# A change to a kernel

A Trainium2 kernel in Tile. Each change is traced through the code before it is run; then its result is given, and at the end why.

## The inputs

From the reference program:

~~~python
D_MODEL = 1024
BATCH = 1
SEQ = 512
DEPTH = 1
D_MIX = D_MODEL
D_SSM = D_MIX // 2
SSM_GROUP = 16
N_SSM_GROUPS = D_SSM // SSM_GROUP
SSM_STATE = 64
D_ATTN = D_MIX - D_SSM
HEAD_DIM = 64
N_HEADS = D_ATTN // HEAD_DIM
N_KV_HEADS = 2
KV_REP = N_HEADS // N_KV_HEADS
D_KV = N_KV_HEADS * HEAD_DIM
D_IN = D_SSM + D_ATTN + 2 * D_KV
WINDOW = 128
BLOCK = WINDOW
ROPE_THETA = 500000.0
ROPE_DIM = HEAD_DIM // 4
D_FF = ((8 * D_MODEL // 3 + 255) // 256) * 256
RES_HALF = 0.5
EPS = 1e-6
NEG_INF = -1e30
DT_MIN = 1e-3
DT_MAX = 1e-1
kernel_name = "hymba_s5_swa_sink_macaron"
F32 = jnp.float32
~~~

The reference program's inputs, by name, type and shape:

~~~text
x: float32 [1, 512, 1024]
ffn1_norm: float32 [1, 1024]
ffn1_w_gate: float32 [1, 1024, 2816]
ffn1_w_up: float32 [1, 1024, 2816]
ffn1_w_down: float32 [1, 2816, 1024]
mix_norm: float32 [1, 1024]
w_in: float32 [1, 1024, 1280]
ssm_A_re: float32 [1, 32, 64]
ssm_A_im: float32 [1, 32, 64]
ssm_log_dt: float32 [1, 32]
ssm_B_re: float32 [1, 32, 64, 16]
ssm_B_im: float32 [1, 32, 64, 16]
ssm_C_re: float32 [1, 32, 16, 64]
ssm_C_im: float32 [1, 32, 16, 64]
ssm_D: float32 [1, 512]
ssm_w_glu: float32 [1, 512, 512]
ssm_b_glu: float32 [1, 512]
attn_sinks: float32 [1, 8]
ssm_out_norm: float32 [1, 512]
attn_out_norm: float32 [1, 512]
w_out: float32 [1, 1024, 1024]
ffn2_norm: float32 [1, 1024]
ffn2_w_gate: float32 [1, 1024, 2816]
ffn2_w_up: float32 [1, 1024, 2816]
ffn2_w_down: float32 [1, 2816, 1024]
final_norm: float32 [1024]
~~~

## The kernel

This version passes the check below. Parts that the changes do not touch are left out, as marked.

~~~python
from contextlib import ExitStack
import numpy as np
import concourse.bacc as bacc
import concourse.bass as bass
import concourse.tile as tile
from concourse import mybir
from concourse.bass_utils import run_bass_kernel_spmd
F32 = mybir.dt.float32
F32R = mybir.dt.float32r
I32 = mybir.dt.int32
AF = mybir.ActivationFunctionType
ALU = mybir.AluOpType
AX = mybir.AxisListType
P = 128
D = 1024
L = 512
KT = D // P
DFF = 2816
NF = DFF // P
NG = 32
NP = NG // 2
SC = 16
T = 8
NCH = L // T
NH = 8
HD = 64
HALF = 8
EPS = 1e-6
FGROUPS = ((0, 6), (6, 12), (12, 17), (17, 22))
RND = 12582912.0
ORDER = "Y0 Q0 Q1 S0 Q2 Q3 E0 S1 Y1 T0 E1 Z0 V0 S2 T1 Z1 E2 V1 O0 S3 G0 T2 E3 O1 G1 V2 G2 T3 O2 V3 G3 O3"
PIO2 = [float.fromhex("0x1.92p+0"), float.fromhex("0x1.fb4p-12"), float.fromhex("0x1.4442d18469899p-24")]
def lay_out(inp):
    g = {n: np.asarray(a, dtype=a.dtype) for n, a in inp.items()}
    c = np.ascontiguousarray
    out = {}
    out["xT"] = c(g["x"].reshape(L, D).T.reshape(KT, P, L))
    def wtiles(w):
        k, m = w.shape
        return w.reshape(k // P, P, m // P, P).transpose(2, 1, 0, 3)
    for i in (1, 2):
        gt = wtiles(g[f"ffn{i}_w_gate"][0])
        up = wtiles(g[f"ffn{i}_w_up"][0])
        out[f"wgu{i}"] = c(np.stack([gt, up], axis=1))
        out[f"wd{i}"] = c(wtiles(g[f"ffn{i}_w_down"][0]))
    w_in = g["w_in"][0]
    out["wu"] = c(wtiles(w_in[:, :512]))
    wq = w_in[:, 512:1024].reshape(D, 2, 4, HD).transpose(0, 2, 1, 3).reshape(D, 512)
    out["wq"] = c(wq.reshape(4, 2, P, 512).transpose(0, 2, 1, 3))
    out["wkv"] = c(w_in[:, 1024:].reshape(2, 4, P, 256).transpose(0, 2, 1, 3))
    out["wglu"] = c(wtiles(g["ssm_w_glu"][0]).reshape(2, 2, P, 4, P).transpose(0, 2, 1, 3, 4).reshape(2, P, 8, P))
    wo = wtiles(g["w_out"][0]).reshape(4, 2, P, 2, 4, P)
    out["wout"] = c(wo.transpose(3, 0, 2, 1, 4, 5).reshape(2, 4, P, 8, P))
    def cols(v):
        return v.reshape(-1, P).T
    out["gains"] = c(np.concatenate(
        [cols(g["ffn1_norm"][0]), cols(g["mix_norm"][0]), cols(g["ffn2_norm"][0]), cols(g["final_norm"]),
         cols(g["ssm_out_norm"][0]), cols(g["attn_out_norm"][0]), cols(g["ssm_b_glu"][0]),
         np.tile(g["attn_sinks"][0][None, :], (P, 1))], axis=1))
    def dup(a):
        return np.tile(a.T, (2, 1))
    out["sprm"] = c(np.concatenate(
        [dup(g["ssm_A_re"][0]), dup(g["ssm_A_im"][0]), np.tile(g["ssm_log_dt"][0][None, :], (P, 1))], axis=1))
    def pairs(a):
        return a.reshape(NP, 2 * 64, SC).transpose(1, 0, 2).reshape(P, NP * SC)
    out["sB"] = c(np.concatenate([pairs(g["ssm_B_re"][0]), pairs(g["ssm_B_im"][0])], axis=1))
    cre = g["ssm_C_re"][0].transpose(2, 0, 1)
    cim = g["ssm_C_im"][0].transpose(2, 0, 1)
    out["sC"] = c(np.stack([np.concatenate([cre, cim]).reshape(P, 512),
                            np.concatenate([cim, cre]).reshape(P, 512)], axis=1))
    cbd = np.zeros((2, 2, 64, NP, 2, SC), np.float32)
    for g2 in range(2):
        cbd[0, g2, :, :, g2] = cre[:, g2::2]
        cbd[1, g2, :, :, g2] = cim[:, g2::2]
    out["sCbd"] = c(cbd.reshape(2, P, 512).transpose(1, 0, 2))
    dp = np.zeros((P, NG, SC), np.float32)
    dd = g["ssm_D"][0].reshape(NG, SC)
    for ch in range(SC):
        dp[112 + ch, :, ch] = dd[:, ch]
    out["sD"] = c(dp.reshape(P, 512))
    inv = np.float32(500000.0) ** (-np.arange(HALF, dtype=np.float32) * np.float32(2.0) / np.float32(16.0))
    ang = np.arange(L, dtype=np.float32)[:, None] * inv.astype(np.float32)[None, :]
    cs, sn = np.cos(ang.astype(np.float64)), np.sin(ang.astype(np.float64))
    tab = np.concatenate([cs, cs, -sn, sn], axis=1).astype(np.float32)
    tab = tab.reshape(4, P, 32).transpose(1, 0, 2).reshape(P, 128)
    q = np.arange(P)[:, None]
    s = np.arange(2 * P)[None, :]
    diff = q + P - s
    mask = np.where((diff >= 0) & (diff < P), 0.0, -1e30)
    sgn = np.where(np.arange(P) < 64, 1.0, -1.0)[:, None]
    out["cst"] = c(np.concatenate([np.eye(P), np.ones((P, P)), tab, mask, sgn], axis=1).astype(np.float32))
    return out
class Body:
    def __init__(self, ctx, tc, d, out):
        self.tc, self.nc, self.d, self.out = tc, tc.nc, d, out
        self.cp = ctx.enter_context(tc.tile_pool(name="cp", bufs=1))
        self.wp = ctx.enter_context(tc.tile_pool(name="wp", bufs=3))
        self.tp = ctx.enter_context(tc.tile_pool(name="tp", bufs=2))
        self.m2p = ctx.enter_context(tc.tile_pool(name="m2p", bufs=45))
        self.pp = ctx.enter_context(tc.tile_pool(name="pp", bufs=8, space=bass.MemoryType.PSUM))
        self.dp = ctx.enter_context(tc.tile_pool(name="dp", bufs=1, space=bass.MemoryType.DRAM))
    def m2(self, dt=F32, name="m2"):
        return self.m2p.tile([P, 512], dt, name=name, tag="m2")
    def ps(self, name="ps"):
        return self.pp.tile([P, 512], F32, name=name, tag="ps")
    def tiny(self, n, name, dt=F32):
        return self.tp.tile([P, n], dt, name=name)
    def weight(self, src, cols, shape=None):
        nc = self.nc
        raw = self.wp.tile([P, 1024], F32, name="wraw")[:, :cols]
        nc.sync.dma_start(raw, src)
        hi = self.wp.tile([P, 1024], F32R, name="whi")[:, :cols]
        nc.scalar.copy(hi, raw)
        lo = self.wp.tile([P, 1024], F32R, name="wlo")[:, :cols]
        nc.vector.tensor_tensor(lo, raw, hi.bitcast(F32), op=ALU.subtract)
        return hi, lo
    def mm3(self, out, wh, wl, xh, xl, start, stop):
        mm = self.nc.tensor.matmul
        mm(out, wh, xh, start=start, stop=False)
        mm(out, wh, xl, start=False, stop=False)
        mm(out, wl, xh, start=False, stop=stop)
    def split_gain(self, x, g):
        nc = self.nc
        hi = self.m2(F32R, "hi")
        nc.scalar.activation(hi, x, AF.Copy, scale=g)
        lo = self.m2(F32R, "lo")
        nc.vector.scalar_tensor_tensor(lo, x, g, hi.bitcast(F32), op0=ALU.mult, op1=ALU.subtract)
        return hi, lo
    def split(self, x):
        nc = self.nc
        hi = self.m2(F32R, "hi")
        nc.scalar.copy(hi, x)
        lo = self.m2(F32R, "lo")
        nc.vector.tensor_tensor(lo, x, hi.bitcast(F32), op=ALU.subtract)
        return hi, lo
    def rsqrt(self, v, n):
        nc = self.nc
        y = self.tiny(n, "rs_y")
        nc.vector.tensor_scalar(y.bitcast(I32), v.bitcast(I32), -0.5, 1597463007.0, op0=ALU.mult, op1=ALU.add)
        for _ in range(3):
            t = self.tiny(n, "rs_t")
            nc.vector.tensor_tensor(t, y, y, op=ALU.mult)
            u = self.tiny(n, "rs_u")
            nc.vector.scalar_tensor_tensor(u, t, -0.5, v, op0=ALU.mult, op1=ALU.mult)
            z = self.tiny(n, "rs_y")
            nc.vector.scalar_tensor_tensor(z, u, 1.5, y, op0=ALU.add, op1=ALU.mult)
            y = z
        return y
    def rstd_tok(self, pieces, dim):
        nc = self.nc
        pr = self.ps("pr")
        for tt in range(4):
            for i, s in enumerate(pieces):
                nc.tensor.matmul(pr[:, tt:tt + 1], s[:, tt * P:(tt + 1) * P], self.ones[:, 0:1],
                                 start=(i == 0), stop=(i == len(pieces) - 1))
        v = self.tiny(4, "rs_v")
        nc.vector.tensor_scalar(v, pr[:, 0:4], 1.0 / dim, EPS, op0=ALU.mult, op1=ALU.add)
        return self.rsqrt(v, 4)
    def rstd_bcast(self, rtok):
        nc = self.nc
        dg = self.m2(name="dg")
        nc.vector.tensor_tensor(dg.rearrange("p (t q) -> p t q", t=4),
                                self.ident.rearrange("p (o q) -> p o q", o=1).broadcast_to([P, 4, P]),
                                rtok.rearrange("p (t o) -> p t o", o=1).broadcast_to([P, 4, P]), op=ALU.mult)
        pr = self.ps("prb")
        nc.tensor.matmul(pr, self.ones, dg, start=True, stop=True)
        r = self.m2(name="R")
        nc.scalar.copy(r, pr)
        return r
    class SumSq:
        def __init__(self, b):
            self.b, self.acc, self.n = b, None, 0
            self.pieces = []
        def add(self, x, last=False):
            b = self.b
            sq = b.m2(name="sq")
            b.nc.scalar.activation(sq, x, AF.Square)
            if last:
                self.pieces = [self.acc, sq]
            elif self.acc is None:
                self.acc = sq
            else:
                b.nc.gpsimd.tensor_tensor(self.acc, self.acc, sq, op=ALU.add)
    def consts(self):
        nc = self.nc
        self.cst = self.cp.tile([P, 641], F32, name="cst")
        self.gains = self.cp.tile([P, 52], F32, name="gains")
        nc.scalar.dma_start(self.gains, self.d["gains"])
        self.ident = self.cst[:, 0:128]
        self.ones = self.cst[:, 128:256]
        self.rope = self.cst[:, 256:384].rearrange("p (t c) -> p t c", t=4)
        self.mask = self.cst[:, 384:640]
        self.sgn = self.cst[:, 640:641]
        gs = self.gains
        self.g_ffn1, self.g_mix, self.g_ffn2, self.g_fin = (gs[:, i * 8:i * 8 + 8] for i in range(4))
        self.g_ssm, self.g_attn, self.b_glu = (gs[:, 32 + i * 4:36 + i * 4] for i in range(3))
        self.sinks = gs[:, 44:52]
    def start(self):
        nc = self.nc
        self.x = []
        for k in range(KT):
            x = self.cp.tile([P, 512], F32, name=f"x{k}")
            nc.scalar.dma_start(x, self.d["xT"][k])
            self.x.append(x)
        nc.scalar.dma_start(self.cst, self.d["cst"])
    def prenorm(self, g):
        self.xg = []
        self.ss = self.SumSq(self)
        self.next_gain = g
    def prenorm_tile(self, m):
        g = self.next_gain
        if g is not None:
            self.xg.append(self.split_gain(self.x[m], g[:, m:m + 1]))
        self.ss.add(self.x[m], last=(m == KT - 1))
    def norm_tok(self):
        self.rtok = self.rstd_tok(self.ss.pieces, D)
    def norm_bcast(self):
        self.R = self.rstd_bcast(self.rtok)
    def ffn(self, i, next_gain, extra):
        nc = self.nc
        xg = self.xg
        wgu, wd = self.d[f"wgu{i}"], self.d[f"wd{i}"]
        def background():
            if extra:
                extra.pop(0)()
        for gi, (f0, f1) in enumerate(FGROUPS):
            acts = []
            for f in range(f0, f1):
                pair = []
                for gu in range(2):
                    wh, wl = self.weight(wgu[f, gu].rearrange("p k m -> p (k m)"), 1024)
                    ps = self.ps("gu")
                    for k in range(KT):
                        self.mm3(ps, wh[:, k * P:(k + 1) * P], wl[:, k * P:(k + 1) * P], xg[k][0], xg[k][1],
                                 k == 0, k == KT - 1)
                    pair.append(ps)
                    if f == 0:
                        (self.norm_bcast if gu else self.norm_tok)()
                    else:
                        background()
                R = self.R
                g = self.m2(name="g")
                nc.vector.tensor_tensor(g, pair[0], R, op=ALU.mult)
                s = self.m2(name="s")
                nc.scalar.activation(s, g, AF.Silu)
                u = self.m2(name="u")
                nc.vector.tensor_tensor(u, pair[1], R, op=ALU.mult)
                a = self.m2(name="a")
                nc.vector.tensor_tensor(a, s, u, op=ALU.mult)
                acts.append(self.split(a))
            last = gi == len(FGROUPS) - 1
            if last:
                self.prenorm(next_gain)
            nf = f1 - f0
            for m in range(KT):
                wh, wl = self.weight(wd[m, :, f0:f1].rearrange("p k m -> p (k m)"), nf * P)
                ps = self.ps("dn")
                for j in range(nf):
                    self.mm3(ps, wh[:, j * P:(j + 1) * P], wl[:, j * P:(j + 1) * P], acts[j][0], acts[j][1],
                             j == 0, j == nf - 1)
                nc.vector.scalar_tensor_tensor(self.x[m], ps, 0.5, self.x[m], op0=ALU.mult, op1=ALU.add)
                if last:
                    self.prenorm_tile(m)
                else:
                    background()
        while extra:
            extra.pop(0)()
    def prep_steps(self):
        nc, cp, tp, d = self.nc, self.cp, self.tp, self.d
        V, G = nc.vector, nc.gpsimd
        steps = []
        def step(f):
            steps.append(f)
            return f
        S = self
        def tt(out, a, b, op, eng=None):
            (eng or V).tensor_tensor(out, a, b, op=op)
        def ts(out, a, s1, op0, s2=None, op1=None):
            if s2 is None:
                V.tensor_scalar(out, a, s1, None, op0=op0)
            else:
                V.tensor_scalar(out, a, s1, s2, op0=op0, op1=op1)
        def stt(out, a, s, b, op0, op1):
            V.scalar_tensor_tensor(out, a, s, b, op0=op0, op1=op1)
        scr = {}
        def t32(name):
            if name not in scr:
                if scr.get("n", 16) == 16:
                    scr["tile"] = self.m2(name="scr")
                    scr["n"] = 0
                scr[name] = scr["tile"][:, scr["n"] * NG:(scr["n"] + 1) * NG]
                scr["n"] += 1
            return scr[name]
        def rint(out, a, scale):
            t = self.tiny(NG, "s_rint")
            ts(t, a, scale, ALU.mult, RND, ALU.add)
            ts(out, t, RND, ALU.subtract)
        def poly(out, r, cs, first):
            p = self.tiny(NG, "s_pl")
            ts(p, r, cs[0], ALU.mult)
            for cc in cs[1:]:
                q = self.tiny(NG, "s_pl")
                stt(q, p, cc, r, ALU.add, ALU.mult)
                p = q
            ts(out, p, first, ALU.add)
        def exp(out, x):
            xc = t32("xc")
# ... lines 308 to 326 left out
        prm = cp.tile([P, 3 * NG], F32, name="s_prm")
        are, aim, ldt = (prm[:, i * NG:(i + 1) * NG] for i in range(3))
        ar, ai, er, cs_, sn_, zr, zi = (cp.tile([P, NG], F32, name=f"s_{n}")
                                        for n in ("ar", "ai", "er", "c", "s", "zr", "zi"))
        @step
        def _():
            nc.sync.dma_start(prm, d["sprm"])
            dt = t32("dt")
            exp(dt, ldt)
            x = t32("x")
            tt(x, are, dt, ALU.mult)
            S.phi = t32("phi")
            tt(S.phi, aim, dt, ALU.mult)
            exp(er, x)
# ... lines 341 to 395 left out
        pr = {n: cp.tile([P, NP], F32, name=f"p_{n}") for n in ("ar", "ai", "er", "c", "s", "zr", "zi")}
        @step
        def _():
            for n, src in (("ar", ar), ("ai", ai), ("er", er), ("c", cs_), ("s", sn_), ("zr", zr), ("zi", zi)):
                v = src.rearrange("p (q g) -> p q g", g=2)
                for g2 in range(2):
                    V.tensor_copy(pr[n][g2 * 64:g2 * 64 + 64], v[g2 * 64:g2 * 64 + 64, :, g2])
        def big(name):
            return cp.tile([P, 4096], F32, name=name, tag="big", bufs=2)
        S.big = big
        aB = big("aB").rearrange("p (r q s c) -> p r q s c", r=2, q=NP, s=T)
        def bc(v, n):
            k = v.shape[1]
            return v.rearrange("p (q o) -> p q o", o=1).broadcast_to([P, k, n])
        def half(t, i):
            return t[:, i * 256:(i + 1) * 256].rearrange("p (q c) -> p q c", q=NP)
        @step
# ... lines 413 to 426 left out
            def f():
                arb, aib = bc(pr["ar"], SC), bc(pr["ai"], SC)
                x, y = aB[:, 0, :, s + 1], aB[:, 1, :, s + 1]
                t = S.m2(name="tB")
                t2 = S.m2(name="tB2")
                tt(half(t, 0), x, arb, ALU.mult, G)
                tt(half(t, 1), y, aib, ALU.mult, G)
                tt(aB[:, 0, :, s], half(t, 0), half(t, 1), ALU.subtract, G)
                tt(half(t2, 0), y, arb, ALU.mult, G)
                tt(half(t2, 1), x, aib, ALU.mult, G)
                tt(aB[:, 1, :, s], half(t2, 0), half(t2, 1), ALU.add, G)
# ... lines 438 to 442 left out
        def matv(r, q4):
            def f():
                ps = S.ps("tV")
                for i in range(4):
                    q = q4 * 4 + i
                    nc.tensor.transpose(ps[:, i * P:(i + 1) * P], aB[:, r, q].rearrange("p s c -> p (s c)"), S.ident)
                (nc.scalar.copy if q4 % 2 else V.tensor_copy)(S.matV[r][:, q4 * 512:(q4 + 1) * 512], ps)
            return f
# ... lines 451 to 453 left out
        dz = S.dp.tile([SC, NG, 15, SC], F32, name="dz")
# ... lines 455 to 478 left out
        def _():
            S.matC = big("matC").rearrange("p (g s c) -> p g s c", g=NG, s=T)
            pq = [S.m2(name="sC") for _ in range(2)]
            for i in range(2):
                nc.sync.dma_start(pq[i], d["sC"][:, i])
            x0, y0 = S.m2(name="X0"), S.m2(name="Y")
            ts(x0, pq[0], S.sgn, ALU.mult)
            ts(y0, pq[1], -1.0, ALU.mult)
            st["x"] = x0.rearrange("p (g c) -> p g c", c=SC)
            st["y"] = y0.rearrange("p (g c) -> p g c", c=SC)
# ... lines 489 to 508 left out
        S.rho = cp.tile([P, NP, NCH], F32, name="rho")
        S.ec = cp.tile([P, NP, NCH], F32, name="ec")
        S.es = cp.tile([P, NP, NCH], F32, name="es")
# ... lines 512 to 563 left out
    def load_matT(self):
        self.matT = self.big("matT").rearrange("p (g x) -> p g x", g=NG)
        zv = self.dz.rearrange("c g b e -> c g (b e)")
        for j in range(T):
            self.nc.sync.dma_start(self.matT[j * SC:(j + 1) * SC], zv[:, :, j * SC:(j + T) * SC])
    def mixing(self):
        nc, d = self.nc, self.d
        V, A, G, PE = nc.vector, nc.scalar, nc.gpsimd, nc.tensor
        xg = self.xg
        self.du = self.dp.tile([512, 512], F32, name="du")
# ... lines 574 to 592 left out
        rq = self.tiny(4, "rq")
        V.tensor_scalar(rq, rtok, 0.125, None, op0=ALU.mult)
        self.v = self.m2(name="v").rearrange("p (t c) -> p t c", t=4)
        self.kT = self.m2(name="kT")
        self.qT = [None] * 4
        pkv = [self.ps("pkv") for _ in range(4)]
        for c in range(2):
            wh, wl = self.weight(d["wkv"][c].rearrange("p k m -> p (k m)"), 1024)
            for kk in range(4):
                k = c * 4 + kk
                for t in range(4):
                    xs = [xg[k][i][:, t * P:(t + 1) * P] for i in range(2)]
                    wsl = slice(kk * 256, (kk + 1) * 256)
                    o = pkv[t][:, 0:256]
                    PE.matmul(o, xs[0], wh[:, wsl], start=(k == 0), stop=False)
                    PE.matmul(o, xs[0], wl[:, wsl], start=False, stop=False)
                    PE.matmul(o, xs[1], wh[:, wsl], start=False, stop=(k == KT - 1))
        ks = []
        for t in range(4):
            kt = self.tp.tile([P, 2, HD], F32, name="kt", bufs=4)
            A.activation(kt.rearrange("p h e -> p (h e)"), pkv[t][:, 0:P], AF.Copy, scale=rtok[:, t:t + 1])
            A.activation(self.v[:, t], pkv[t][:, P:2 * P], AF.Copy, scale=rtok[:, t:t + 1])
            self.apply_rope(kt, t, 2)
            ks.append(kt)
        self.ssm_state(0)
        pq = [self.ps("pq") for _ in range(4)]
        for c in range(4):
            wh, wl = self.weight(d["wq"][c].rearrange("p k m -> p (k m)"), 1024)
            for kk in range(2):
                k = c * 2 + kk
                for t in range(4):
                    xs = [xg[k][i][:, t * P:(t + 1) * P] for i in range(2)]
                    wsl = slice(kk * 512, (kk + 1) * 512)
                    PE.matmul(pq[t], xs[0], wh[:, wsl], start=(k == 0), stop=False)
                    PE.matmul(pq[t], xs[0], wl[:, wsl], start=False, stop=False)
                    PE.matmul(pq[t], xs[1], wh[:, wsl], start=False, stop=(k == KT - 1))
            if c == 0:
                self.ssm_state(1)
                self.load_matT()
            if c == 1:
                ps = self.ps("tk")
                for t in range(4):
                    PE.transpose(ps[:, t * P:(t + 1) * P], ks[t].rearrange("p h e -> p (h e)"), self.ident)
                A.copy(self.kT, ps)
        qs = []
        for t in range(4):
            q = self.m2(name="q").rearrange("p (h e) -> p h e", h=NH)
            A.activation(q.rearrange("p h e -> p (h e)"), pq[t], AF.Copy, scale=rq[:, t:t + 1])
            self.apply_rope(q, t, NH)
            qs.append(q)
        def tq(t):
            ps = self.ps("tq")
            for j in range(4):
                PE.transpose(ps[:, j * P:(j + 1) * P], qs[t][:, 2 * j:2 * j + 2].rearrange("p h e -> p (h e)"), self.ident)
            self.qT[t] = self.m2(name="qT").rearrange("p (j q) -> p j q", j=4)
            V.tensor_copy(self.qT[t].rearrange("p j q -> p (j q)"), ps)
        self.sc, self.probs = {}, {}
        self.attn = [(self.m2(F32R, "ah"), self.m2(F32R, "al")) for _ in range(4)]
        self.ss_ssm = self.SumSq(self)
        self.s2 = []
        self.y = [None] * 4
        self.ys = [None] * 4
        run = {"Q": tq, "S": self.scores, "E": self.softmax, "T": self.probs_t, "V": self.values, "O": self.attn_out,
               "Y": self.ssm_out, "Z": self.ssm_out_t, "G": self.glu}
        for step in ORDER.split():
            run[step[0]](int(step[1]))
        def half(w, m, src):
            ps = self.ps("ow")
            for k in range(4):
                c = ((m % 2) * 4 + k) * P
                self.mm3(ps, w[0][:, c:c + P], w[1][:, c:c + P], src[k][0], src[k][1], k == 0, k == 3)
            return ps
        self.prenorm(self.g_ffn2)
        for m in range(KT):
            if m % 2 == 0:
                w = self.weight(d["wout"][1, m // 2].rearrange("p k m -> p (k m)"), 1024)
            ps = half(w, m, self.attn)
            V.tensor_tensor(self.x[m], ps, self.x[m], op=ALU.add)
            if m == 2:
                rs = self.rstd_tok(self.ss_ssm.pieces, 512)
            if m == 5:
                Rs = self.rstd_bcast(rs)
        for m in range(KT):
            if m % 2 == 0:
                w = self.weight(d["wout"][0, m // 2].rearrange("p k m -> p (k m)"), 1024)
            ps = half(w, m, self.s2)
            t = self.m2(name="ot")
            V.tensor_tensor(t, ps, Rs, op=ALU.mult)
            V.tensor_tensor(self.x[m], t, self.x[m], op=ALU.add)
            self.prenorm_tile(m)
    def u_out(self, m, ps):
        u = self.m2(name="u")
        self.nc.vector.tensor_tensor(u.rearrange("p (s n) -> p s n", s=T), ps.rearrange("p (n s) -> p s n", s=T),
                                     self.R.rearrange("p (n s) -> p s n", s=T), op=ALU.mult)
        self.nc.sync.dma_start(self.du[m * P:(m + 1) * P], u)
    def u_load(self, h):
        duv = self.du.rearrange("(g c) (s n) -> s c g n", c=SC, s=T)
        U = self.cp.tile([P, 16, NCH], F32, name="U", tag="u4", bufs=2)
        for s in range(T):
            self.nc.sync.dma_start(U[s * SC:(s + 1) * SC], duv[s][:, h * 16:(h + 1) * 16])
        self.U[h] = U
    def apply_rope(self, t, tt, nh):
        V = self.nc.vector
        cc = self.rope[:, tt, 0:16].rearrange("p (o e) -> p o e", o=1).broadcast_to([P, nh, 16])
        sn = self.rope[:, tt, 16:32].rearrange("p (o e) -> p o e", o=1)
        a = self.tp.tile([P, nh, 16], F32, name="ra")
        b = self.tp.tile([P, nh, 16], F32, name="rb")
        V.tensor_tensor(a, t[:, :, 0:16], cc, op=ALU.mult)
        V.tensor_tensor(b[:, :, 0:8], t[:, :, 8:16], sn[:, :, 0:8].broadcast_to([P, nh, 8]), op=ALU.mult)
        V.tensor_tensor(b[:, :, 8:16], t[:, :, 0:8], sn[:, :, 8:16].broadcast_to([P, nh, 8]), op=ALU.mult)
        V.tensor_tensor(t[:, :, 0:16], a, b, op=ALU.add)
    def ssm_state(self, h):
        nc = self.nc
        V, G, PE = nc.vector, nc.gpsimd, nc.tensor
        U = self.U[h]
        pv = [self.ps("pv") for _ in range(2)]
        for r in range(2):
            for qq in range(8):
                q = h * 8 + qq
                for g2 in range(2):
                    PE.matmul(pv[r][g2 * 64:(g2 + 1) * 64, qq * 64:(qq + 1) * 64],
                              self.matV[r][:, q * P + g2 * 64:q * P + g2 * 64 + 64],
                              U[:, 2 * qq + g2], start=True, stop=True)
        ec, es, rho = (t[:, h * 8:(h + 1) * 8].rearrange("p q n -> p (q n)") for t in (self.ec, self.es, self.rho))
        t = [self.m2(name=f"ri{i}") for i in range(4)]
        V.tensor_tensor(t[0], pv[0], ec, op=ALU.mult)
        V.tensor_tensor(t[1], pv[1], es, op=ALU.mult)
        V.tensor_tensor(t[2], pv[1], ec, op=ALU.mult)
        V.tensor_tensor(t[3], pv[0], es, op=ALU.mult)
        zr, zi = self.m2(name="zr"), self.m2(name="zi")
        G.tensor_tensor(zr, t[0], t[1], op=ALU.add)
        G.tensor_tensor(zi, t[2], t[3], op=ALU.subtract)
        wr, wi = self.m2(name="wr"), self.m2(name="wi")
        V.tensor_tensor_scan(wr, rho, zr, 0.0, op0=ALU.mult, op1=ALU.add)
        V.tensor_tensor_scan(wi, rho, zi, 0.0, op0=ALU.mult, op1=ALU.add)
        t = [self.m2(name=f"ro{i}") for i in range(4)]
        V.tensor_tensor(t[0], wr, ec, op=ALU.mult)
        G.tensor_tensor(t[1], wi, es, op=ALU.mult)
        V.tensor_tensor(t[2], wr, es, op=ALU.mult)
        G.tensor_tensor(t[3], wi, ec, op=ALU.mult)
        tv = [a.rearrange("p (q n) -> p q n", q=8) for a in t]
        self.S[h] = []
        for i in range(2):
            st = self.m2(name="S").rearrange("p (g n) -> p g n", g=8)
            self.S[h].append(st)
            G.memset(st[:, :, 0:1], 0.0)
            sv = st.rearrange("p (q g) n -> p q g n", g=2)
            qs = slice(4 * i, 4 * i + 4)
            for g2 in range(2):
                ip = slice(g2 * 64, g2 * 64 + 64)
                V.tensor_tensor(sv[0:64, :, g2, 1:], tv[0][ip, qs, :-1], tv[1][ip, qs, :-1], op=ALU.subtract)
                V.tensor_tensor(sv[64:128, :, g2, 1:], tv[2][ip, qs, :-1], tv[3][ip, qs, :-1], op=ALU.add)
    def ssm_out(self, h):
        nc = self.nc
        A, V, PE = nc.scalar, nc.vector, nc.tensor
        U = self.U[h]
        yg = self.cp.tile([P, T, 8, SC], F32, name="yg", tag="u4", bufs=2)
        for i in range(2):
            ps = self.ps("py")
            for g4 in range(4):
                for m2 in range(2):
                    gg = m2 * 8 + i * 4 + g4
                    g = h * 16 + gg
                    o = ps[m2 * 64:(m2 + 1) * 64, g4 * P:(g4 + 1) * P]
                    PE.matmul(o, U[:, gg], self.matT[:, g], start=True, stop=False)
                    PE.matmul(o, self.S[h][m2][:, gg - m2 * 8], self.matC[:, g].rearrange("p s c -> p (s c)"),
                              start=False, stop=True)
            A.activation(yg[:, :, i * 4:(i + 1) * 4].rearrange("p s g c -> p g s c"),
                         ps.rearrange("p (g s c) -> p g s c", g=4, s=T), AF.Gelu_apprx_tanh)
        self.yg = getattr(self, "yg", {})
        self.yg[h] = yg
    def ssm_out_t(self, h):
        nc = self.nc
        A, V, PE = nc.scalar, nc.vector, nc.tensor
        yg = self.yg[h]
        for m2 in range(2):
            m = 2 * h + m2
            self.y[m], self.ys[m] = self.m2(name="y"), (self.m2(F32R, "yh"), self.m2(F32R, "yl"))
        for j in range(2):
            ps = self.ps("ty")
            for s4 in range(4):
                s = j * 4 + s4
                PE.transpose(ps[:, s4 * P:(s4 + 1) * P], yg[:, T - 1 - s].rearrange("p g c -> p (g c)"), self.ident)
            pv = ps.rearrange("p (s m n) -> p s m n", s=4, m=2)
            for m2 in range(2):
                m = 2 * h + m2
                y, hi, lo = (t[:, j * 256:(j + 1) * 256] for t in (self.y[m], *self.ys[m]))
                sv = lambda t: t.rearrange("p (s n) -> p s n", s=4)
                A.copy(sv(hi), pv[:, :, m2])
                V.tensor_copy(sv(y), pv[:, :, m2])
                V.tensor_tensor(lo, y, hi.bitcast(F32), op=ALU.subtract)
    def glu(self, m):
        nc = self.nc
        if m % 2 == 0:
            self.wg = self.weight(self.d["wglu"][m // 2].rearrange("p k m -> p (k m)"), 1024)
        ps = self.ps("glu")
        for k in range(4):
            c = ((m % 2) * 4 + k) * P
            self.mm3(ps, self.wg[0][:, c:c + P], self.wg[1][:, c:c + P], self.ys[k][0], self.ys[k][1], k == 0, k == 3)
        sg = self.m2(name="sg")
        nc.scalar.activation(sg, ps, AF.Sigmoid, bias=self.b_glu[:, m:m + 1])
        y2 = self.m2(name="y2")
        nc.vector.tensor_tensor(y2.rearrange("p (n s) -> p s n", s=T), self.y[m].rearrange("p (s n) -> p s n", s=T),
                                sg.rearrange("p (s n) -> p s n", s=T), op=ALU.mult)
        self.ss_ssm.add(y2, last=(m == 3))
        self.s2.append(self.split_gain(y2, self.g_ssm[:, m:m + 1]))
    def scores(self, b):
        nc = self.nc
        V, A, PE = nc.vector, nc.scalar, nc.tensor
        nk = 1 if b == 0 else 2
        k0 = max(b - 1, 0) * P
        W = nk * P
        mask = self.mask[:, 2 * P - W:]
        mx = self.tiny(NH, "mx")
        sc = []
        for hp in (0, 2, 1, 3):
            ps = self.ps("sc")
            for i in range(2):
                h = hp * 2 + i
                rows = slice((h // 4) * 64, (h // 4) * 64 + 64)
                PE.matmul(ps[:, i * 256:i * 256 + W], self.qT[b][rows, h % 4], self.kT[rows, k0:k0 + W],
                          start=True, stop=True)
            s = self.m2(name="s")
            for i in range(2):
                h = hp * 2 + i
                V.tensor_tensor_reduce(s[:, i * 256:i * 256 + W], ps[:, i * 256:i * 256 + W], mask, 1.0, -3.0e38,
                                       op0=ALU.add, op1=ALU.max, accum_out=mx[:, h:h + 1])
            sc.append((hp, s))
        m = self.tiny(NH, "m")
        V.tensor_tensor(m, mx, self.sinks, op=ALU.max)
        ng = self.tp.tile([P, NH], F32, name="ng", bufs=4)
        V.tensor_scalar(ng, m, -1.0, None, op0=ALU.mult)
        ds = self.tp.tile([P, NH], F32, name="ds", bufs=4)
        V.tensor_tensor(ds, self.sinks, m, op=ALU.subtract)
        self.sc[b] = (sc, ng, ds)
    def softmax(self, b):
        nc = self.nc
        V, A = nc.vector, nc.scalar
        W = P if b == 0 else 2 * P
        sc, ng, ds = self.sc[b]
        sums, es = self.tiny(NH, "sums"), self.tiny(NH, "es")
        prs = []
        for hp, s in sc:
            pr = self.m2(name="pr")
            for i in range(2):
                h = hp * 2 + i
                A.activation(pr[:, i * 256:i * 256 + W], s[:, i * 256:i * 256 + W], AF.Exp, bias=ng[:, h:h + 1],
                             accum_out=sums[:, h:h + 1])
            prs.append((hp, pr))
        A.activation(es, ds, AF.Exp)
        den = self.tiny(NH, "den")
        V.tensor_tensor(den, sums, es, op=ALU.add)
        rec = self.tp.tile([P, NH], F32, name="rec", bufs=4)
        V.reciprocal(rec, den)
        self.probs[b] = (prs, rec)
    def probs_t(self, b):
        nc = self.nc
        V, A, PE = nc.vector, nc.scalar, nc.tensor
        nk = 1 if b == 0 else 2
        W = nk * P
        prs, rec = self.probs[b]
        pts = {}
        for n, (hp, pr) in enumerate(prs):
            ps = self.ps("pt")
            for i in range(2):
                for kb in range(nk):
                    c = (i * nk + kb) * P
                    PE.transpose(ps[:, c:c + P], pr[:, i * 256 + kb * P:i * 256 + (kb + 1) * P], self.ident)
            pt = self.m2(name="pt")
            (A.copy if n % 2 else V.tensor_copy)(pt[:, :2 * W], ps[:, :2 * W])
            pts[hp] = pt
        self.probs[b] = (prs, rec, pts)
    def values(self, b):
        nc = self.nc
        V, A, PE = nc.vector, nc.scalar, nc.tensor
        nk = 1 if b == 0 else 2
        k0 = max(b - 1, 0)
        prs, rec, pts = self.probs[b]
        po = self.ps("po")
        for hp, _ in prs:
            for h in (2 * hp, 2 * hp + 1):
                kv = h // 4
                for kb in range(nk):
                    c = ((h % 2) * nk + kb) * P
                    PE.matmul(po[:, h * HD:(h + 1) * HD], pts[hp][:, c:c + P],
                              self.v[:, k0 + kb, kv * HD:(kv + 1) * HD], start=(kb == 0), stop=(kb == nk - 1))
        ya = self.m2(name="ya")
        V.tensor_tensor(ya.rearrange("p (h e) -> p h e", h=NH), po.rearrange("p (h e) -> p h e", h=NH),
                        rec.rearrange("p (h o) -> p h o", o=1).broadcast_to([P, NH, HD]), op=ALU.mult)
        sq, ssq = self.m2(name="sq"), self.tiny(1, "ssq")
        A.activation(sq, ya, AF.Square, accum_out=ssq)
        vv = self.tiny(1, "vv")
        V.tensor_scalar(vv, ssq, 1.0 / 512, EPS, op0=ALU.mult, op1=ALU.add)
        rr = self.rsqrt(vv, 1)
        yn = self.m2(name="yn")
        V.tensor_scalar(yn, ya, rr, None, op0=ALU.mult)
        self.probs[b] = yn
    def attn_out(self, b):
        nc = self.nc
        yn = self.probs[b]
        ps = self.ps("ty")
        for k in range(4):
            nc.tensor.transpose(ps[:, k * P:(k + 1) * P], yn[:, k * P:(k + 1) * P], self.ident)
        for k in range(4):
            g = self.g_attn[:, k:k + 1]
            hi, lo = (a[:, b * P:(b + 1) * P] for a in self.attn[k])
            nc.scalar.activation(hi, ps[:, k * P:(k + 1) * P], AF.Copy, scale=g)
            nc.vector.scalar_tensor_tensor(lo, ps[:, k * P:(k + 1) * P], g, hi.bitcast(F32),
                                           op0=ALU.mult, op1=ALU.subtract)
    def finish(self):
        nc = self.nc
        self.norm_tok()
        self.norm_bcast()
        for m in range(KT):
            o = self.m2(name="o")
            nc.vector.scalar_tensor_tensor(o, self.x[m], self.g_fin[:, m:m + 1], self.R, op0=ALU.mult, op1=ALU.mult)
            nc.sync.dma_start(self.out[m], o)
def kernel(**inputs):
    arrs = lay_out(inputs)
    nc = bacc.Bacc("TRN2", target_bir_lowering=False, num_devices=1)
    d = {n: nc.dram_tensor(n, a.shape, F32, kind="ExternalInput").ap() for n, a in arrs.items()}
    out = nc.dram_tensor("out", (KT, P, L), F32, kind="ExternalOutput").ap()
    with tile.TileContext(nc, schedule_with_timeline_sim=True) as tc, ExitStack() as ctx:
        b = Body(ctx, tc, d, out)
        b.consts()
        b.start()
        b.prenorm(b.g_ffn1)
        for m in range(KT):
            b.prenorm_tile(m)
        b.ffn(1, b.g_mix, b.prep_steps())
        b.mixing()
        b.ffn(2, None, [])
        b.finish()
    r = run_bass_kernel_spmd(nc, [arrs], core_ids=[0])
    o = r.results[0]["out"]
    return np.ascontiguousarray(o.reshape(D, L).T).reshape(1, L, D)
~~~

## The check

Each version is built for the chip and then run in the instruction-level simulator with its race detector on. The run must end, and the outputs must be finite and agree with the reference within bounds. A version can fail by a data race, a semaphore race, a deadlock, NaN or inf, wrong values, a read of memory that it has not written, or a refusal by the build. The simulator fills memory that was never written with NaN and refuses most reads of bytes that still belong to an earlier tile. Tile gives a tile its slot at its first write; tiles of one tag take their slots in the order in which the code first writes them, while other ready work may be reordered; a deadlock over slots is found when the kernel is built. The race detector takes semaphore waits and drains, with what follows from them, as order. Queue order serves between TensorE's matmuls and transposes, except in the row-tile case below; on another engine it does not order a compute instruction's write after an earlier compute instruction's read, whatever the distance. It also counts as data races, when nothing orders them, two engines on one PSUM bank and 32-partition quadrant, reads included; two matmuls from different row tiles of one tiling mode into one bank and quadrant; and two Pool instructions in which different Q7 cores both read or both write the same 16 partitions, the cores being counted from each operand's start partition. A wait on an engine's compute instruction covers its earlier compute instructions. Most reads of SBUF or PSUM bytes last written under another tensor's name are refused, padding included.

## Change 1, to the kernel above

~~~diff
--- before.py
+++ after.py
@@ -26,9 +26,10 @@
 HD = 64
 HALF = 8
 EPS = 1e-6
-FGROUPS = ((0, 6), (6, 12), (12, 17), (17, 22))
+FGROUPS = {1: ((0, 6), (6, 12), (12, 17), (17, 22)), 2: ((0, 6), (6, 12), (12, 18), (18, 22))}
 RND = 12582912.0
-ORDER = "Y0 Q0 Q1 S0 Q2 Q3 E0 S1 Y1 T0 E1 Z0 V0 S2 T1 Z1 E2 V1 O0 S3 G0 T2 E3 O1 G1 V2 G2 T3 O2 V3 G3 O3"
+ORDER = "Y0 Q0 Q1 S0 Q2 Q3 E0 S1 Y1 T0 E1 Z0 V0 S2 T1 Z1 E2 G0 V1 O0 S3 G1 T2 G2 E3 O1 G3 V2 N0 T3 O2 V3 N1 D0 D1 D2 D3 W0 W1 W2 W3 O3 " \
+        "X0 X1 X2 X3 W4 X4 W5 X5 W6 X6 W7 X7"
 PIO2 = [float.fromhex("0x1.92p+0"), float.fromhex("0x1.fb4p-12"), float.fromhex("0x1.4442d18469899p-24")]
 def lay_out(inp):
     g = {n: np.asarray(a, dtype=a.dtype) for n, a in inp.items()}
@@ -105,15 +106,19 @@
         return self.pp.tile([P, 512], F32, name=name, tag="ps")
     def tiny(self, n, name, dt=F32):
         return self.tp.tile([P, n], dt, name=name)
-    def weight(self, src, cols, shape=None):
-        nc = self.nc
-        raw = self.wp.tile([P, 1024], F32, name="wraw")[:, :cols]
-        nc.sync.dma_start(raw, src)
-        hi = self.wp.tile([P, 1024], F32R, name="whi")[:, :cols]
+    def weight_tiles(self):
+        return (self.wp.tile([P, 1024], F32, name="wraw"), self.wp.tile([P, 1024], F32R, name="whi"),
+                self.wp.tile([P, 1024], F32R, name="wlo"))
+    def weight_part(self, tiles, src, c0, c1):
+        nc = self.nc
+        raw, hi, lo = (t[:, c0:c1] for t in tiles)
+        nc.sync.dma_start(raw, src[:, c0:c1])
         nc.scalar.copy(hi, raw)
-        lo = self.wp.tile([P, 1024], F32R, name="wlo")[:, :cols]
         nc.vector.tensor_tensor(lo, raw, hi.bitcast(F32), op=ALU.subtract)
-        return hi, lo
+    def weight(self, src, cols):
+        t = self.weight_tiles()
+        self.weight_part(t, src, 0, cols)
+        return t[1][:, :cols], t[2][:, :cols]
     def mm3(self, out, wh, wl, xh, xl, start, stop):
         mm = self.nc.tensor.matmul
         mm(out, wh, xh, start=start, stop=False)
@@ -197,12 +202,22 @@
         self.sinks = gs[:, 44:52]
     def start(self):
         nc = self.nc
-        self.x = []
+        self.prenorm(self.g_ffn1)
+        self.x = [self.cp.tile([P, 512], F32, name=f"x{k}") for k in range(KT)]
+        src = self.d["wgu1"][0]
+        ws = []
         for k in range(KT):
-            x = self.cp.tile([P, 512], F32, name=f"x{k}")
-            nc.scalar.dma_start(x, self.d["xT"][k])
-            self.x.append(x)
-        nc.scalar.dma_start(self.cst, self.d["cst"])
+            if k in (0, 1, 4):
+                gu, c0, c1 = ((0, 0, 512), (0, 512, 1024), (1, 0, 1024))[(0, 1, 4).index(k)]
+                if c0 == 0:
+                    ws.append(self.weight_tiles())
+                self.weight_part(ws[gu], src[gu].rearrange("p k m -> p (k m)"), c0, c1)
+            nc.sync.dma_start(self.x[k], self.d["xT"][k])
+            self.xg.append(self.split_gain(self.x[k], self.g_ffn1[:, k:k + 1]))
+        for k in range(KT):
+            self.ss.add(self.x[k], last=(k == KT - 1))
+        nc.sync.dma_start(self.cst, self.d["cst"])
+        self.first = [(w[1], w[2]) for w in ws]
     def prenorm(self, g):
         self.xg = []
         self.ss = self.SumSq(self)
@@ -223,12 +238,16 @@
         def background():
             if extra:
                 extra.pop(0)()
-        for gi, (f0, f1) in enumerate(FGROUPS):
+        groups = FGROUPS[i]
+        for gi, (f0, f1) in enumerate(groups):
             acts = []
             for f in range(f0, f1):
                 pair = []
                 for gu in range(2):
-                    wh, wl = self.weight(wgu[f, gu].rearrange("p k m -> p (k m)"), 1024)
+                    if i == 1 and f == 0:
+                        wh, wl = self.first[gu]
+                    else:
+                        wh, wl = self.weight(wgu[f, gu].rearrange("p k m -> p (k m)"), 1024)
                     ps = self.ps("gu")
                     for k in range(KT):
                         self.mm3(ps, wh[:, k * P:(k + 1) * P], wl[:, k * P:(k + 1) * P], xg[k][0], xg[k][1],
@@ -248,8 +267,10 @@
                 a = self.m2(name="a")
                 nc.vector.tensor_tensor(a, s, u, op=ALU.mult)
                 acts.append(self.split(a))
-            last = gi == len(FGROUPS) - 1
+            last = gi == len(groups) - 1
             if last:
+                if i == 2:
+                    return self.tail(f0, acts)
                 self.prenorm(next_gain)
             nf = f1 - f0
             for m in range(KT):
@@ -649,37 +670,31 @@
         self.sc, self.probs = {}, {}
         self.attn = [(self.m2(F32R, "ah"), self.m2(F32R, "al")) for _ in range(4)]
         self.ss_ssm = self.SumSq(self)
-        self.s2 = []
+        self.s2, self.y2 = [None] * 4, []
         self.y = [None] * 4
         self.ys = [None] * 4
+        wt, po = {}, {}
+        def out_half(half, m):
+            key = (half, m // 2)
+            if key not in wt:
+                wt[key] = self.weight(d["wout"][half, m // 2].rearrange("p k m -> p (k m)"), 1024)
+            w = wt[key]
+            if half == 0:
+                po[m] = self.ps("ow")
+            for k in range(4):
+                c = ((m % 2) * 4 + k) * P
+                src = (self.s2, self.attn)[half][k]
+                self.mm3(po[m], w[0][:, c:c + P], w[1][:, c:c + P], src[0], src[1], half == 0 and k == 0,
+                         half == 1 and k == 3)
+            if half == 1:
+                V.tensor_tensor(self.x[m], po[m], self.x[m], op=ALU.add)
+                self.prenorm_tile(m)
+        self.prenorm(self.g_ffn2)
         run = {"Q": tq, "S": self.scores, "E": self.softmax, "T": self.probs_t, "V": self.values, "O": self.attn_out,
-               "Y": self.ssm_out, "Z": self.ssm_out_t, "G": self.glu}
+               "Y": self.ssm_out, "Z": self.ssm_out_t, "G": self.glu, "N": self.ssm_rstd, "D": self.ssm_norm,
+               "W": lambda m: out_half(0, m), "X": lambda m: out_half(1, m)}
         for step in ORDER.split():
             run[step[0]](int(step[1]))
-        def half(w, m, src):
-            ps = self.ps("ow")
-            for k in range(4):
-                c = ((m % 2) * 4 + k) * P
-                self.mm3(ps, w[0][:, c:c + P], w[1][:, c:c + P], src[k][0], src[k][1], k == 0, k == 3)
-            return ps
-        self.prenorm(self.g_ffn2)
-        for m in range(KT):
-            if m % 2 == 0:
-                w = self.weight(d["wout"][1, m // 2].rearrange("p k m -> p (k m)"), 1024)
-            ps = half(w, m, self.attn)
-            V.tensor_tensor(self.x[m], ps, self.x[m], op=ALU.add)
-            if m == 2:
-                rs = self.rstd_tok(self.ss_ssm.pieces, 512)
-            if m == 5:
-                Rs = self.rstd_bcast(rs)
-        for m in range(KT):
-            if m % 2 == 0:
-                w = self.weight(d["wout"][0, m // 2].rearrange("p k m -> p (k m)"), 1024)
-            ps = half(w, m, self.s2)
-            t = self.m2(name="ot")
-            V.tensor_tensor(t, ps, Rs, op=ALU.mult)
-            V.tensor_tensor(self.x[m], t, self.x[m], op=ALU.add)
-            self.prenorm_tile(m)
     def u_out(self, m, ps):
         u = self.m2(name="u")
         self.nc.vector.tensor_tensor(u.rearrange("p (s n) -> p s n", s=T), ps.rearrange("p (n s) -> p s n", s=T),
@@ -795,7 +810,17 @@
         nc.vector.tensor_tensor(y2.rearrange("p (n s) -> p s n", s=T), self.y[m].rearrange("p (s n) -> p s n", s=T),
                                 sg.rearrange("p (s n) -> p s n", s=T), op=ALU.mult)
         self.ss_ssm.add(y2, last=(m == 3))
-        self.s2.append(self.split_gain(y2, self.g_ssm[:, m:m + 1]))
+        self.y2.append(y2)
+    def ssm_rstd(self, i):
+        if i == 0:
+            self.rs = self.rstd_tok(self.ss_ssm.pieces, 512)
+        else:
+            self.Rs = self.rstd_bcast(self.rs)
+    def ssm_norm(self, m):
+        V = self.nc.vector
+        yn = self.m2(name="yn")
+        V.scalar_tensor_tensor(yn, self.y2[m], self.g_ssm[:, m:m + 1], self.Rs, op0=ALU.mult, op1=ALU.mult)
+        self.s2[m] = self.split(yn)
     def scores(self, b):
         nc = self.nc
         V, A, PE = nc.vector, nc.scalar, nc.tensor
@@ -899,14 +924,60 @@
             nc.scalar.activation(hi, ps[:, k * P:(k + 1) * P], AF.Copy, scale=g)
             nc.vector.scalar_tensor_tensor(lo, ps[:, k * P:(k + 1) * P], g, hi.bitcast(F32),
                                            op0=ALU.mult, op1=ALU.subtract)
-    def finish(self):
-        nc = self.nc
-        self.norm_tok()
-        self.norm_bcast()
-        for m in range(KT):
-            o = self.m2(name="o")
-            nc.vector.scalar_tensor_tensor(o, self.x[m], self.g_fin[:, m:m + 1], self.R, op0=ALU.mult, op1=ALU.mult)
-            nc.sync.dma_start(self.out[m], o)
+    def tail(self, f0, acts):
+        nc = self.nc
+        nf = NF - f0
+        wd = self.d["wd2"]
+        hi = self.cp.tile([P, 4096], F32R, name="tailhi", tag="big", bufs=2)
+        lo = self.cp.tile([P, 4096], F32R, name="taillo", tag="big", bufs=2)
+        for q in range(4):
+            raw = self.wp.tile([P, 1024], F32, name="wraw")
+            nc.sync.dma_start(raw.rearrange("p (a c) -> p a c", a=2),
+                              wd[2 * q:2 * q + 2, :, f0:].rearrange("a p k m -> p a (k m)"))
+            c = slice(q * 1024, (q + 1) * 1024)
+            nc.scalar.copy(hi[:, c], raw)
+            nc.vector.tensor_tensor(lo[:, c], raw, hi[:, c].bitcast(F32), op=ALU.subtract)
+        for h in range(2):
+            t = slice(h * 256, (h + 1) * 256)
+            acc = None
+            for m in range(KT):
+                ps = self.ps("dn")[:, 0:256]
+                for j in range(nf):
+                    c = slice((m * nf + j) * P, (m * nf + j + 1) * P)
+                    self.mm3(ps, hi[:, c], lo[:, c], acts[j][0][:, t], acts[j][1][:, t], j == 0, j == nf - 1)
+                x = self.x[m][:, t]
+                nc.vector.scalar_tensor_tensor(x, ps, 0.5, x, op0=ALU.mult, op1=ALU.add)
+                sq = self.m2(name="sq")[:, 0:256]
+                nc.scalar.activation(sq, x, AF.Square)
+                if m == 0:
+                    acc = sq
+                elif m < KT - 1:
+                    nc.gpsimd.tensor_tensor(acc, acc, sq, op=ALU.add)
+            pr = self.ps("pr")
+            for tt in range(2):
+                for n, s in enumerate((acc, sq)):
+                    nc.tensor.matmul(pr[:, tt:tt + 1], s[:, tt * P:(tt + 1) * P], self.ones[:, 0:1],
+                                     start=(n == 0), stop=(n == 1))
+            v = self.tiny(2, "rs_v2")
+            nc.vector.tensor_scalar(v, pr[:, 0:2], 1.0 / D, EPS, op0=ALU.mult, op1=ALU.add)
+            r = self.rsqrt(v, 2)
+            dg = self.m2(name="dg")[:, 0:256]
+            for tt in range(2):
+                nc.vector.tensor_scalar(dg[:, tt * P:(tt + 1) * P], self.ident, r[:, tt:tt + 1], None, op0=ALU.mult)
+            prb = self.ps("prb")[:, 0:256]
+            nc.tensor.matmul(prb, self.ones, dg, start=True, stop=True)
+            R = self.m2(name="R")[:, 0:256]
+            nc.scalar.copy(R, prb)
+            for m in range(KT):
+                o = self.m2(name="o")[:, 0:256]
+                x, g = self.x[m][:, t], self.g_fin[:, m:m + 1]
+                if m % 3 == 2:
+                    xg = self.m2(name="xg")[:, 0:256]
+                    nc.scalar.activation(xg, x, AF.Copy, scale=g)
+                    nc.gpsimd.tensor_tensor(o, xg, R, op=ALU.mult)
+                else:
+                    nc.vector.scalar_tensor_tensor(o, x, g, prb, op0=ALU.mult, op1=ALU.mult)
+                (nc.scalar if m % 2 else nc.sync).dma_start(self.out[m][:, t], o)
 def kernel(**inputs):
     arrs = lay_out(inputs)
     nc = bacc.Bacc("TRN2", target_bir_lowering=False, num_devices=1)
@@ -916,13 +987,9 @@
         b = Body(ctx, tc, d, out)
         b.consts()
         b.start()
-        b.prenorm(b.g_ffn1)
-        for m in range(KT):
-            b.prenorm_tile(m)
         b.ffn(1, b.g_mix, b.prep_steps())
         b.mixing()
         b.ffn(2, None, [])
-        b.finish()
     r = run_bass_kernel_spmd(nc, [arrs], core_ids=[0])
     o = r.results[0]["out"]
     return np.ascontiguousarray(o.reshape(D, L).T).reshape(1, L, D)
~~~

### Trace

1. Hunks in diff order, without judgement.
 - Constants: `FGROUPS` becomes a dict; block 2 ends with (12, 18), (18, 22). `ORDER` moves G earlier and adds N, D, W and X.
 - `weight` is divided into `weight_tiles` and `weight_part`; pool `wp`, names wraw, whi, wlo.
 - `start`: x, first weights and `cst` go over the sync queue; xg splits and squares are made here (tag m2).
 - `ffn`: groups by `i`, `self.first` for the first two weights, early `return self.tail(f0, acts)`.
 - `mixing`: `out_half(0, m)` and `out_half(1, m)` accumulate in one PSUM tile `po[m]`.
 - `glu` keeps `y2`; `ssm_rstd` and `ssm_norm` are new (tags rs_y, m2, ps).
 - `tail` replaces `finish`: two "big" tiles, halves of 256 columns, output from two queues.
 - The `kernel` calls follow.

2. `weight_part`: are all bytes of the first weight written? Parts 0:512 and 512:1024 of `ws[0]` are loaded, copied and subtracted; `ws[1]` is 0:1024. Two of three `wp` slots are used per name. `weight` passes `src[:, 0:cols]`, and returns `t[1][:, :cols], t[2][:, :cols]`. Every read is inside written columns.

3. `start`: `consts()` runs before it and issues the `gains` load, which `split_gain` reads. The new `self.prenorm(self.g_ffn1)` sets `self.xg` and `self.ss`. The loop makes 16 m2 tiles; then eight squares pass through `ss.add`, the last giving `[acc, sq]`. About 18 of 45 m2 slots stay occupied. `cst` is loaded before `norm_tok` uses `self.ones`. Complete.

4. `ffn`: block 1 keeps its groups. Block 2 takes 6, 6, 6 and 4 columns; a weight of 6*128 = 768 columns fits in 1024. At most 16 xg plus 12 split activations and a few temporaries are held in m2, under 45. The early return skips only `while extra`, and `extra` is `[]` there.

5. PSUM in the new order. W0 to W3 write `po[0]` to `po[3]`, four of eight banks; O3 takes one more. X0 to X3 free four, then W4, X4 and the rest alternate. `po[m]` starts with `half == 0 and k == 0` and stops with `half == 1 and k == 3`. Could another group's start clear its bits? Each `po[m]` is a [P, 512] fp32 tile, 2 KiB, one bank alone, so no other group shares its zero region, which the Trainium skill's PSUM page gives as the bank times the quadrants written. The sum is valid because `ssm_norm` already multiplies `self.Rs` into `yn`.

6. `self.s2[m]` is filled by D0 to D3, before W0 in code; `self.attn` is complete after O3, before X0. `prenorm(self.g_ffn2)` now precedes the loop, but `xg = self.xg` in `mixing` was taken earlier, so the q and kv matmuls are unaffected. Lines 574 to 592 are left out.

7. `N0` and `N1`: where does the value between them live? `self.rs = self.rstd_tok(...)` returns the last `z = self.tiny(n, "rs_y")` of `rsqrt`. `tiny` allocates from `tp`, which has `bufs=2`, under the name rs_y, so each such tile shares two slots. Its last reader is `rstd_bcast(self.rs)` in N1, through the `dg` multiply. The old code called the two at m == 2 and m == 5 of the projection loop, with only `half` and an add between.

8. What runs between them now? `ORDER` has "N0 T3 O2 V3 N1". T3 and O2 allocate no rs_y. V3 is `values(3)`, which has `rr = self.rsqrt(vv, 1)`. Slots by hand, with A and B:
 - N0: y in A, z1 in B, z2 in A once y has been read, z3 in B. `self.rs` is B; A frees after z3 is written.
 - V3: the initial `y` takes A. The first `z = self.tiny(n, "rs_y")` needs a slot while `scalar_tensor_tensor(z, u, 1.5, y, ...)` still reads A. B is held by `self.rs` until N1's `dg` has read it.
 So z in V3 waits on `dg`.

9. Can `dg` be issued ahead of V3's blocked chain? It reads `self.rs` and `self.ident`, both available, and reordering of ready work is allowed. But `dg = self.m2(name="dg")` has tag m2, and tiles of one tag are first written in code order. V3 contains `yn = self.m2(name="yn")`, written by `V.tensor_scalar(yn, ya, rr, None, op0=ALU.mult)`, and it stands before N1's `dg`. `yn` needs `rr`, the third z of V3's `rsqrt`, behind the blocked first z. The cycle is: z (V3) waits for the slot of `self.rs`; that slot waits for `dg`; `dg` must follow `yn`; `yn` waits for z.

10. Does anything else release B? The only readers of `self.rs` are in `rstd_bcast`. Free m2 slots do not help, since order within the tag binds. Other rs_y tiles: V0 to V2 each finish their `rr` with their own `yn` before N0, so they leave no extra slot. The cycle is therefore independent of engine timing.

11. Tail, briefly. Source `wd[2q:2q+2, :, 18:]` gives [128, 2, 512]; it fits 1024 columns, and `(m * nf + j) * P` ends at 8*4*128 = 4096, so hi and lo are fully written. The big slots had matC and matT, last read in Y1. The Pool add takes `acc` and `sq` from SBUF, and the Pool multiply takes `xg` and `R`, the SBUF copy, while `prb` in PSUM is read only by ScalarE and VectorE: legal engines. `rs_y` in the tail: r is read by the two `dg` writes before the next half's chain needs more than one free slot, and no m2 write stands between that depends on a later `rsqrt`.

12. Weighing: arithmetic, PSUM grouping and the tail hold in the printed lines. The move of `values(3)` between `ssm_rstd(0)` and `ssm_rstd(1)` closes a slot cycle on rs_y and m2 on any schedule, met when the kernel is built, before any data is computed. The forecast is a deadlock found by the build.

Verdict before the run: it deadlocks (chance of passing: 4 in 100).

### Result

The version deadlocked.

~~~text
DeadlockException: Deadlock detected!
Tile whi_4938 (needed by I-4941, InstTensorCopy from kernel.py::116) is waiting for a slot of tag 'whi' (without tag= or offset=, a tile's tag is its name) of pool 'wp' (bufs=3); all of that tag's slots are held by whi_4816, whi_4848, whi_4893.
Tile wraw_5061 (needed by I-5064, InstDMACopy from kernel.py::115) is waiting for a slot of tag 'wraw' (without tag= or offset=, a tile's tag is its name) of pool 'wp' (bufs=3); all of that tag's slots are held by wraw_4937, wraw_4983, wraw_5002.
Tile rs_y_4769 (needed by I-4770, InstTensorScalarPtr from kernel.py::151) is waiting for a slot of tag 'rs_y' (without tag= or offset=, a tile's tag is its name) of pool 'tp' (bufs=2); all of that tag's slots are held by rs_y_4696, rs_y_4763.
If the tiles on a line above must be live at the same time, raise bufs= for their tag or give some of them another tag.
  line 986, in kernel: with tile.TileContext(nc, schedule_with_timeline_sim=True) as tc, ExitStack() as ctx:
~~~

## Trying a fix

Steps 8 and 9 found it: rs_y_4696 is `self.rs`, rs_y_4763 is V3's first y, and rs_y_4769 is its first z. The whi and wraw lines are W and X weights queued behind it. N1 must precede V3; this needs no extra SBUF.

~~~diff
--- before.py
+++ after.py
@@ -29,5 +29,5 @@
 FGROUPS = {1: ((0, 6), (6, 12), (12, 17), (17, 22)), 2: ((0, 6), (6, 12), (12, 18), (18, 22))}
 RND = 12582912.0
-ORDER = "Y0 Q0 Q1 S0 Q2 Q3 E0 S1 Y1 T0 E1 Z0 V0 S2 T1 Z1 E2 G0 V1 O0 S3 G1 T2 G2 E3 O1 G3 V2 N0 T3 O2 V3 N1 D0 D1 D2 D3 W0 W1 W2 W3 O3 " \
+ORDER = "Y0 Q0 Q1 S0 Q2 Q3 E0 S1 Y1 T0 E1 Z0 V0 S2 T1 Z1 E2 G0 V1 O0 S3 G1 T2 G2 E3 O1 G3 V2 N0 T3 O2 N1 V3 D0 D1 D2 D3 W0 W1 W2 W3 O3 " \
         "X0 X1 X2 X3 W4 X4 W5 X5 W6 X6 W7 X7"
 PIO2 = [float.fromhex("0x1.92p+0"), float.fromhex("0x1.fb4p-12"), float.fromhex("0x1.4442d18469899p-24")]
~~~

With N1 first, `dg` comes before V3's `yn` in m2 order and its read frees the slot of `self.rs`, so V3's chain has both rs_y slots. R then stays live across V3, one m2 tile more, with about twenty of 45 in use. No tile is added. The remaining risk is a fault in the new tail or start, which the build stop hid; the printed lines show none. Chance of passing: 87 in 100.

The patched version passed the check.

The pass confirms that the slot cycle is gone and that no second fault lay behind it for this check; the patched version was not run on a chip. The patch cures the fault and gives up only V3 as work between N0 and N1; T3 and O2 stay there. "N1 must precede V3" is too strong: a tile of its own for `self.rs` would also break the cycle. `rsqrt` still returns a tile of the two-slot tag rs_y.

## Why change 1 failed

The rule is the check's own: tiles of one tag are first written in code order, so a free m2 slot could not let `dg` pass V3's `yn`. Before the change no `rsqrt` stood between `rs = self.rstd_tok(...)` and `Rs = self.rstd_bcast(rs)`, so the returned tile never met another chain on rs_y.

On a chip. The build stops while the instructions are being ordered, so no program exists and nothing reaches a chip.

The trace in hindsight. Steps 8 and 9 decided it, and both hold: the slots of rs_y by hand, then the order of `yn` before `dg` within m2.

Step 7 is false in a detail: "with only `half` and an add between". At m == 4 the old loop also calls `self.weight(...)`, since m % 2 == 0; it makes no rs_y or m2 tile, so the conclusion stands. Step 4 is also false in a detail, "The early return skips only `while extra`": the return also skips `self.prenorm(next_gain)` and the last group's loop over m with its down projection, which `tail` does instead; the forecast does not rest on it.

The forecast did not mention the whi and wraw waits. The tail checks of step 11 concern code that the patched version keeps unchanged, and it passed the check. Step 6 notes that lines 574 to 592 are left out; the cycle does not rest on them.

To carry over. When a reordering widens the gap between a helper's returned tile and its last reader, count that tile against its tag's slots together with every tile of that tag now first written in the gap, whichever code makes it. Then check whether the reader's output tile must, by its own tag's order, follow one that depends on those tiles.
